# A change to a kernel

A Trainium2 kernel in raw Bass. Each change is traced through the code before it is run; then its result is given, and at the end why.

## The inputs

From the reference program:

~~~python
D_MODEL = 1024
BATCH = 1
SEQ = 256
DEPTH = 1
EPS = 1e-6
POOL_WINDOWS = (2, 4, 8, 16)
N_POOL_GROUPS = len(POOL_WINDOWS)
POOL_WIDTH = D_MODEL // 2
POOL_GC = POOL_WIDTH // N_POOL_GROUPS
HEAD_DIM = 64
N_Q_HEADS = (D_MODEL // 2) // HEAD_DIM
N_KV_HEADS = 2
GROUP = N_Q_HEADS // N_KV_HEADS
ATTN_WIDTH = N_Q_HEADS * HEAD_DIM
KV_WIDTH = N_KV_HEADS * HEAD_DIM
WINDOW = 128
BLOCK = 128
NEG_INF = -1e30
ROPE_THETA = 500000.0
ROT_DIM = HEAD_DIM // 4
N_BRANCHES = 2
GATE_WIDTH = N_BRANCHES * D_MODEL
IN_SPLITS = (POOL_WIDTH, POOL_WIDTH + ATTN_WIDTH, POOL_WIDTH + ATTN_WIDTH + KV_WIDTH,
             POOL_WIDTH + ATTN_WIDTH + 2 * KV_WIDTH)
IN_WIDTH = POOL_WIDTH + ATTN_WIDTH + 2 * KV_WIDTH + GATE_WIDTH
D_FF = 4 * D_MODEL
DEPTH_2 = 2
GRID_W = 64
CTX_LEN = 256
N_MIXERS = 3
FFN_HIDDEN = -(-8 * D_MODEL // (3 * 256)) * 256
CONV_WIDTH = 3
MLA_HEADS = D_MODEL // 64
MLA_Q_LORA = 3 * D_MODEL // 4
MLA_KV_LORA = D_MODEL // 4
MLA_NOPE = 64
MLA_ROPE = 32
def setup_inputs(seed=0):
    out = dict(first_inputs(seed))
    for name, value in second_inputs(seed + 1).items():
        if name != "x":
            out[name + "_2"] = value
    return out
def setup_inputs(seed=0):
    import zlib
    import numpy as np
    out = dict(_drawn_inputs(seed))
    spreads = {}
    factors = {'b_in': 3.151,
     'attn_sinks': 4.764,
     'ctx_2': 24.871,
     'norm_mix_g_2': 6.808,
     'norm_ffn_g_2': 64.0,
     'conv_b_2': 64.0,
     'mla_q_norm_g_2': 64.0,
     'mla_w_q_up_2': 10.459,
     'mla_kv_norm_g_2': 64.0,
     'mla_qn_nope_g_2': 64.0,
     'mla_qn_rope_g_2': 64.0,
     'mla_kn_nope_g_2': 64.0,
     'mla_kn_rope_g_2': 64.0,
     'c_ctx_2': 3.572,
     'mla_w_in_2': 2.849,
     'mla_w_kv_up_2': 2.822,
     'mla_w_out_2': 2.831}
    for name, (base, spread) in spreads.items():
        noise = np.random.default_rng([zlib.crc32(name.encode()), seed]).standard_normal(out[name].shape)
        drawn = base * np.exp(spread * noise) if base else spread * noise
        out[name] = jnp.asarray(drawn.astype(out[name].dtype))
    for name, factor in factors.items():
        out[name] = (out[name] * factor).astype(out[name].dtype)
    return out
~~~

## The kernel

This version passes the check below. Parts that the changes do not touch are left out, as marked.

~~~python
import contextlib
from collections import Counter
import concourse.bass as bass
import numpy as np
from concourse import mybir
P = 128
D = 1024
KT = D // P
SEQ = 256
NT = SEQ // P
CHUNK = 4096
COLS = 512
EPS = 1e-6
ALIGN = 512
# ... lines 15 to 17 left out
HD = 64
# ... lines 19 to 24 left out
GH = 4
NOPE, ROPE, VD = 64, 32, 64
QK = NOPE + ROPE
QL, KVL = 768, 256
QKT, KVT = QL // P, KVL // P
MLA_W = (QL + KVL + ROPE) // 3
KEYS = 2 * SEQ
SECTIONS = (
    ("w_in", 2, 4096), ("w_kv", 1, 2048), ("w_gates", 4, 4096), ("w_branch", 4, 4096), ("w_out", 2, 4096), ("mod_scale", 2, 4096),
    ("mlp", 24, 4096), ("mod_gate0", 2, 4096), ("conv_in", 8, 3072), ("conv_out", 2, 4096),
    ("mod_gate1", 2, 4096), ("ffn0_first", 1, 4096), ("ffn0_half", 1, 2048), ("ffn0", 19, 4096),
    ("mod_gate2", 2, 4096), ("mla_in", 2, 4096), ("mod_gate3", 1, 4096), ("mla_q", 4, 2304), ("mla_kv", 4, 1024),
# ... lines 37 to 47 stand in the diff
    for i in range(1, 4):
        out += [weight("mlp", 6 * i + j) for j in (0, 2, 4, 5)]
    first = [mod("mod_gate0", 0), mod("mod_gate0", 1), mod("mlp", 1), mod("mlp", 3), mod("mlp", 7), mod("mlp", 9)]
    for f in range(KT):
# ... lines 52 to 78 stand in the diff
    _at += _n
NCOL = _at
ROW_NAMES = (("sinks", HEADS), ("qn_nope", NOPE), ("qn_rope", ROPE), ("kn_nope", NOPE), ("kn_rope", ROPE))
ROW, _at = {}, 0
# ... lines 83 to 95 left out
    def at(self, name, back=0):
        value = self.n[name] - back
        assert value >= 0, name
        if self.turn is not None and self.per.get(name):
            assert value > 0, name
            return self.turn * self.per[name] + value
        return value
    def step(self, name, k=1):
        self.n[name] += k
        return self.at(name)
# ... lines 106 to 115 left out
def build(nc, a, out):
# ... lines 117 to 119 left out
    def at(name, shape, offset, dtype=f32):
        return nc.alloc_sbuf_tensor_at(name, shape, dtype, offset=base + offset)
    K = 1024
    raw = at("raw", [P, 2, CHUNK], 0)
# ... lines 124 to 129 left out
    XN0 = 136 * K
# ... lines 131 to 140 left out
    cond = at("cond", [P, KT, 38], M1)
# ... lines 142 to 145 left out
    mod_col = at("mod_col", [P, 64, 2], M1 + 6 * K + 64)
    stat = at("stat", [P, 160], M1 + 6 * K + 64 + 512)
    coef = at("coef", [P, 4, KT, 2], M1 + 6 * K + 64 + 512 + 640)
    PH = -(-(M1 + 6 * K + 64 + 512 + 640 + 256) // ALIGN) * ALIGN
# ... lines 150 to 170 left out
    mlp = at("mlp", [P, NT, D], PH + 24 * K)
# ... lines 172 to 177 left out
    z_pad = at("z_pad", [P, 2, SEQ + 2], XN0 + 2 * K)
    conv_y = at("conv_y", [P, 2, SEQ], XN0 + 4 * K + 64)
    conv_m = at("conv_m", [P, 2, 2, SEQ], XN0 + 6 * K + 64)
    h2_hi = at("h2_hi", [P, 4, 2, SEQ], PH + 16 * K, f32r)
    h2_lo = at("h2_lo", [P, 4, 2, SEQ], PH + 24 * K, f32r)
# ... lines 183 to 188 stand in the diff
    kvl_lo = at("kvl_lo", [P, KVT, KEYS], PH + 32 * K, f32r)
    q_nat = at("q_nat", [P, NT, QL], PH + 36 * K)
    kv_nat = at("kv_nat", [P, 2 * NT, KVL], PH + 42 * K)
    pe = at("pe", [P, 2 * NT, ROPE], PH + 46 * K)
    pe_t = at("pe_t", [P, 2 * NT, ROPE], PH + 46 * K + 512)
# ... lines 194 to 216 left out
    def col(name, j, n=1):
        return cols[:, COL[name] + j:COL[name] + j + n]
    def row(name, n):
        return rows[:, ROW[name]:ROW[name] + n]
    def table(name, n, parts=P, j=0):
        return tab[0:parts, TAB[name] + j:TAB[name] + j + n]
    ident = table("ident", P)
    SS, RT, RS = 0, 16, 32
# ... lines 225 to 230 stand in the diff
    small = nc.alloc_psum_tensor("small", [P, COLS], f32)
    S = nc.alloc_semaphore
    loaded = [S("loaded0"), S("loaded1")]
    first_half_loaded = S("first_half_loaded")
# ... lines 235 to 243 left out
    gate_bias_loaded = S("gate_bias_loaded")
    out_done = S("out_done")
    gemm_done = S("gemm_done")
    gemm_read = S("gemm_read")
    tr_done = S("tr_done")
# ... lines 249 to 254 stand in the diff
    cond_zero = S("cond_zero")
    cond_ready = S("cond_ready")
    sel_ready = S("sel_ready")
    ss_done = S("ss_done")
# ... lines 259 to 263 left out
    x_ready = S("x_ready")
# ... lines 265 to 303 left out
        half = width // 2
        return [(h * half, (h + 1) * half) for h in range(2)]
    with nc.Block() as block:
        @block.sync
        def _(sp):
# ... lines 309 to 316 stand in the diff
                first, second = (a["mla_in"][c].rearrange("p (k n) -> p k n", k=KT) for c in range(2))
                dst = raw[:, slot, 0:KT * MLA_W].rearrange("p (k n) -> p k n", k=KT)
                if i == 0:
                    sp.dma_start(dst, first[:, :, 0:MLA_W]).then_inc(loaded[slot], 16)
                elif i == 1:
                    cut = COLS - MLA_W
                    sp.dma_start(dst[:, :, 0:cut], first[:, :, MLA_W:COLS]).then_inc(loaded[slot], 16)
                    sp.dma_start(dst[:, :, cut:MLA_W], second[:, :, 0:MLA_W - cut]).then_inc(rest_loaded[0], 16)
                else:
                    cut = MLA_W - ROPE
                    sp.dma_start(dst[:, :, 0:cut], second[:, :, COLS - cut:COLS]).then_inc(loaded[slot], 16)
                    sp.dma_start(dst[:, :, cut:MLA_W], a["w_pe"]).then_inc(rest_loaded[1], 16)
            for t in range(NT):
                sp.dma_start(x[:, t, :], a["x"][t * P:(t + 1) * P, :]).then_inc(x_loaded[t], 16)
            sp.dma_start(tab[:, :], a["tab"][:, 0:NTAB]).then_inc(const_loaded, 16)
            sp.dma_start(cols[:, :], a["cols"]).then_inc(const_loaded, 16)
            sp.dma_start(rows[:, :], a["rows"].rearrange("(o n) -> o n", o=1).to_broadcast([P, NROW])).then_inc(const_loaded, 16)
            for i, (section, k, width, _) in enumerate(STREAM):
# ... lines 335 to 337 left out
                elif i == 0:
                    half = width // 2
                    sp.dma_start(raw[:, 0, 0:half], a[section][k][:, 0:half]).then_inc(first_half_loaded, 16)
                    sp.dma_start(raw[:, 0, half:width], a[section][k][:, half:width]).then_inc(loaded[0], 16)
                else:
                    sp.dma_start(raw[:, i % 2, 0:width], a[section][k]).then_inc(loaded[i % 2], 16)
            for t in range(NT):
                sp.wait_ge(x_ready, X_UPDATES - NT + 1 + t)
                sp.dma_start(out[t * P:(t + 1) * P, :], x[:, t, :]).then_inc(out_done, 16)
            sp.wait_ge(out_done, 16 * NT)
        @block.gpsimd
        def _(pool):
            def gate_bias(g, slots):
                src = a["mod_gate_b"][2 * g:2 * g + 2, :].rearrange("(o a) n -> o (a n)", o=1).to_broadcast([P, D])
                for k in slots:
                    pool.dma_start(gate[:, k, :], src).then_inc(gate_bias_loaded, 16)
            pool.wait_ge(gemm_done, UNITS_BEFORE_CONV)
# ... lines 355 to 363 stand in the diff
                pool.wait_ge(pe_chain, n.step("chain"))
            every = [P, 2 * NT, ROPE]
            pool.wait_ge(pe_rstd, 1)
            chained(pool.tensor_tensor(pe[:, :, :], pe[:, :, :],
                                       stat[:, RS + 8:RS + 12].rearrange("p (t o) -> p t o", o=1).to_broadcast(every), ALU.mult))
# ... lines 369 to 381 left out
            for tt in range(2 * NT):
                last = pool.tensor_copy(kg[:, tt, :, NOPE:QK], pe[:, tt:tt + 1, :].to_broadcast([P, GH, ROPE]))
            last.then_inc(pe_in_keys, 1)
            def turned_queries(g, t):
# ... lines 386 to 394 left out
                pool.tensor_tensor(src, src, tmp, ALU.add).then_inc(q_rotated, 1)
            def late_keys(g):
                pool.wait_ge(keys_recip, g + 1)
                for tt in range(NT, 2 * NT):
                    k = kg[:, tt, :, 0:NOPE]
                    rstd = stat[:, GQ + NT * GH + GH * tt:GQ + NT * GH + GH * tt + GH].rearrange("p (a o) -> p a o", o=1)
                    pool.tensor_tensor(k, k, rstd.to_broadcast([P, GH, NOPE]), ALU.mult).then_inc(late_keys_ready, 1)
# ... lines 402 to 409 left out
        def _(te):
            n = Count()
            def chunk():
# ... lines 413 to 415 left out
            def split_half(back):
                te.wait_ge(lo_ready, 2 * n.at("chunk") - back)
# ... lines 418 to 429 left out
            def product(dst, terms, second=None, also=None, before_last=None):
                for j, ((sh, sl), (mh, ml)) in enumerate(terms):
# ... lines 432 to 439 left out
                    last = te.matmul(dst, sl, mh, start=False, stop=(j == len(terms) - 1))
                return last
            def product_parts(stationary, second=None):
                b = unit()
                for j, (sh, sl) in enumerate(stationary):
# ... lines 445 to 447 left out
                    last = te.matmul(b[:, 0:SEQ], sl, act_hi[:, 0, j, :], start=False, stop=(j == len(stationary) - 1))
                last.then_inc(gemm_done, 1)
# ... lines 450 to 452 left out
            def turn(pieces):
# ... lines 454 to 456 left out
                dst = turned[(n.n["tr"] - 1) % 2]
                for j, src in enumerate(pieces):
                    m = src.shape[-1]
                    last = te.transpose(dst[0:m, j * P:(j + 1) * P], src, ident)
                last.then_inc(tr_done, 1)
# ... lines 462 to 465 left out
            def mod_product(j, of):
                m = n.step("mod")
                at, slot = MOD_AT[m - 1] // 2, MOD_AT[m - 1] % 2
                te.wait_ge(loaded[slot], 16 * (at + 1))
                if m == 1:
                    te.wait_ge(cond_ready, 1)
                if j == 0 and n.n["batch"]:
                    te.wait_ge(mod_row_ready, n.at("batch"))
                if j == of - 1:
                    n.step("batch")
                for k in range(KT):
                    q = 32 * (k % 4)
                    last = te.matmul(mod_ps[q:q + 32, :], cond[:, k, 6 - 2 * j:38 - 2 * j], raw[:, slot, k * COLS:(k + 1) * COLS],
                                     start=(j == 0 and k < 4), stop=(j == of - 1 and k >= 4))
                last.then_inc(mod_done, 1)
            def small_bank():
                n.step("small")
                if n.n["small"] > 1:
                    te.wait_ge(small_read, n.at("small", 1))
            def mod_turn():
                te.wait_ge(mod_row_ready, n.at("batch"))
                turn([mod_row[:, b * P:(b + 1) * P] for b in range(4)])
            def gate_rows(batch, half, q):
                te.wait_ge(sel_ready, 1)
# ... lines 490 to 495 stand in the diff
            for k, width in enumerate((COLS, COLS, 256)):
                s = chunk()
                for t in range(NT):
# ... lines 499 to 501 left out
                    product(b[:, 0:width], [(act_rows(t, k), weights(s, k * width, (k + 1) * width)) for k in range(KT)],
                            second=0 if width < COLS else 4 if t == 0 else None).then_inc(gemm_done, 1)
            te.wait_ge(gemm_read, n.at("unit"))
            for pair in range(2):
                b = unit()
                for g in (2 * pair, 2 * pair + 1):
# ... lines 508 to 510 left out
                    last = te.matmul(b[:, d0 + P:d0 + 2 * P], proj[:, 1, c0:c0 + P], pool_m[:, g, 2, :], start=False, stop=True)
                last.then_inc(gemm_done, 1)
            def rows_chunk():
                s = chunk()
                for t in range(NT):
                    b = unit()
                    product(b[:, :], [(act_rows(t, k), weights(s, k * COLS, (k + 1) * COLS)) for k in range(KT)],
                            second=4 if t == 0 else None).then_inc(gemm_done, 1)
# ... lines 519 to 525 left out
            def scores(u):
# ... lines 527 to 529 left out
                for e in range(2):
                    last = te.matmul(b[:, e * nk:(e + 1) * nk], qT[:, 2 * p + e, t * P:(t + 1) * P], kT[:, p // 2, 0:nk],
                                     start=True, stop=True)
                last.then_inc(gemm_done, 1)
# ... lines 534 to 536 left out
            def values(u, tr):
# ... lines 538 to 541 left out
                for e in range(2):
                    for j in range(t + 1):
                        last = te.matmul(small[:, (2 * p + e) * HD:(2 * p + e + 1) * HD], pT[:, u % 2, e * (t + 1) + j, :],
                                         proj[:, j, V0 + (p // 2) * HD:V0 + (p // 2 + 1) * HD], start=(j == 0), stop=(j == t))
                last.then_inc(pv_done, 1)
# ... lines 547 to 557 left out
            for pair in range(2):
                b = unit()
                for g in (2 * pair, 2 * pair + 1):
                    last = te.matmul(b[:, (g % 2) * SEQ:(g % 2 + 1) * SEQ], w_pool[:, g, :], diff[:, g, :], start=True, stop=True)
# ... lines 562 to 689 left out
            def gate_up(apart=False):
                s = chunk()
                for f in range(2):
                    for part in range(2):
# ... lines 694 to 700 left out
                        else:
                            product(b[:, :].rearrange("p (s t) -> p s t", s=2), [(cols_of[k], moving(k)) for k in range(KT)],
                                    second=half).then_inc(gemm_done, 1)
# ... lines 704 to 712 left out
            def down0(s, kts, cb, tt):
                b = unit()
                q, t = tt // NT, slice((tt % NT) * P, (tt % NT + 1) * P)
                product(b[:, :], [((h2_hi[:, k, q, t], h2_lo[:, k, q, t]),
                                   weights(s, (kts * cb + k) * COLS, (kts * cb + k + 1) * COLS)) for k in range(kts)],
                        second=0 if cb == 1 and tt == 0 else None,
                        before_last=last_feature if cb == tt == 0 else None).then_inc(gemm_done, 1)
            def down0_all(kts=4):
                features(kts)
                s = chunk()
                for cb in range(2):
                    for tt in range(2 * NT):
                        down0(s, kts, cb, tt)
# ... lines 726 to 740 stand in the diff
            features(4)
            s = chunk()
            def down0_rows(tt):
                down0(s, 4, 0, tt)
                down0(s, 4, 1, tt)
            norm_both(down0_rows, False)
            def latent(c, s, tt, split_at=None):
                b = unit()
                first = 0 if tt < NT else MLA_W - KVL - ROPE
                product(b[:, first:MLA_W], [(act_rows(tt, k), weights(s, k * MLA_W + first, (k + 1) * MLA_W)) for k in range(KT)],
                        second=split_at).then_inc(gemm_done, 1)
            s_kv = chunk()
# ... lines 753 to 774 stand in the diff
            held = {}
            projected = []
            def project(j):
                if j in (0, NT):
                    held["slot"] = chunk()
# ... lines 780 to 787 left out
                if j < NT:
                    t = slice(j * P, (j + 1) * P)
                    last = product(b[:, 0:GH * QK], [((ql_hi[:, k, t], ql_lo[:, k, t]), weights(s, k * GH * QK, (k + 1) * GH * QK))
                                                     for k in range(QKT)], second=3 if j == 0 else None)
                else:
                    t = slice((j - NT) * P, (j - NT + 1) * P)
                    last = product(b[:, :], [((kvl_hi[:, k, t], kvl_lo[:, k, t]), weights(s, k * COLS, (k + 1) * COLS))
                                             for k in range(KVT)], second=1 if j == NT else None)
                last.then_inc(gemm_done, 1)
# ... lines 797 to 799 left out
            def mla_values(g, pair, dst, tr):
                t, p = pair // 2, pair % 2
                te.wait_ge(tr_read, tr)
                for j in range(4):
                    for e in range(2):
                        last = te.matmul(dst[VD * e:VD * (e + 1), p * SEQ + t * P:p * SEQ + (t + 1) * P], v_of[g % 2][:, j, 2 * p + e, :],
                                         prT[:, (2 * pair + e) % 4, j, :], start=(j == 0), stop=(j == 3))
                last.then_inc(pv_done, 1)
            def spread_sums(g, t, dst):
                te.wait_ge(diag_ready, 2 * g + t + 1)
                for p in range(2):
                    for e in range(2):
                        last = te.matmul(dst[VD * e:VD * (e + 1), p * SEQ + t * P:p * SEQ + (t + 1) * P], ones[:, :], diag[:, 2 * p + e, :],
                                         start=True, stop=True)
                last.then_inc(spread_done, 1)
# ... lines 815 to 869 left out
            def o_rows(first=False):
                s = chunk()
                for t in range(NT):
# ... lines 873 to 875 left out
                    product(b[:, :], [((o_hi[:, k, q], o_lo[:, (k + 2) % KT, q]), weights(s, k * COLS, (k + 1) * COLS)) for k in range(KT)],
                            second=4 if t == 0 else None).then_inc(gemm_done, 1)
# ... lines 878 to 889 left out
            def down1(p, kts, since):
                te.wait_ge(hidden_ready, n.at("hidden", since))
                s = chunk()
                for t in range(NT):
                    for cb in range(2):
                        b = unit()
                        product(b[:, :], [((h3_hi[:, p, k, t * P:(t + 1) * P], h3_lo[:, p, k, t * P:(t + 1) * P]),
                                           weights(s, (kts * cb + k) * COLS, (kts * cb + k + 1) * COLS)) for k in range(kts)],
                                second=0 if cb == 1 and t == 0 else None).then_inc(gemm_done, 1)
# ... lines 899 to 904 left out
            with n.loop(te, 2, chunk=6, unit=24, hidden=8):
                group1(1)
                group1(0)
# ... lines 908 to 914 stand in the diff
            def split(width=CHUNK, rest=None, halves=(0, 1)):
                if 0 in halves:
                    n.step("split")
# ... lines 918 to 925 left out
                act.wait_ge(first_half_loaded if c == 1 else loaded[at % 2], turns)
# ... lines 927 to 930 left out
                for first, end in [halves_of(width)[k] for k in halves]:
                    if c == 1 and first:
                        act.wait_ge(loaded[0], turns)
                    part = slice(first, end)
                    act.activation(w_hi[:, s, part], raw[:, at % 2, part], ACT.Copy).then_inc(hi_ready, 1)
            def fetch_root_table():
                act.activation(stat[:, UNREAD:UNREAD + 1], stat[:, EPSC:EPSC + 1], ACT.Sqrt)
            def roots(sources, width):
                for src, junk, k in sources:
                    if n.n["ss"]:
                        act.wait_ge(ss_done, n.at("ss"))
                    act.activation(junk, src, ACT.Square, accum_out=stat[:, SS + k:SS + k + 1]).then_inc(ss_done, 1)
# ... lines 943 to 947 left out
            def rows_out(dst, src, k):
                act.wait_ge(rstd_ready, n.step("rstd"))
                act.activation(dst, src, ACT.Copy, scale=stat[:, RS + k:RS + k + 1]).then_inc(xn_ready, 1)
# ... lines 951 to 959 left out
            def plain_hi(dst):
# ... lines 961 to 964 left out
                act.activation(dst, turned[k][:, 0:width].rearrange("p (a b) -> p a b", a=dst.shape[1]), ACT.Copy).then_inc(tr_hi, 1)
            def act_dst(hi, q, half, t):
                return hi[:, q, 4 * half:4 * half + 4, t * P:(t + 1) * P]
            def mod_copy(mods):
                n.step("batch")
                if n.n["batch"] > 1:
                    act.wait_ge(tr_done, n.at("mod_turned"))
                    if n.n["gate_rows"]:
                        act.wait_ge(small_done, n.at("gate_rows"))
                act.wait_ge(mod_done, n.step("mod", mods))
                act.activation(mod_row[:, :], mod_ps[:, :], ACT.Copy).then_inc(mod_row_ready, 1)
            def mod_turned():
                n.n["mod_turned"] = n.step("tr")
# ... lines 978 to 1138 left out
            def norm_both(ahead):
                def root(tt):
                    act.wait_ge(x_ready, n.step("x"))
# ... lines 1142 to 1155 left out
                scaled_hi([act_dst(act_hi, 1, half, 0) for half in range(2)])
                if ahead:
                    split(KT * MLA_W)
                scaled_hi([act_dst(act_hi, 1, half, 1) for half in range(2)])
# ... lines 1160 to 1169 stand in the diff
                    b = bank[(2 * f) % 4]
                    act.activation(silu[:, f, :], b[:, :], ACT.Silu).then_inc(silu_ready, 1)
                    n.step("unit")
# ... lines 1173 to 1187 stand in the diff
            silu_chunk(2)
            fetch_root_table()
            split(KT * MLA_W, 1)
            n.step("unit", 8)
# ... lines 1192 to 1199 stand in the diff
            act.wait_ge(pe_sum, 1)
            act.activation(stat[:, RT + 8:RT + 12], stat[:, SS + 8:SS + 12], ACT.Sqrt, bias=stat[:, EPSC:EPSC + 1],
                           scale=1.0 / ROPE).then_inc(pe_root, 1)
            for tt in range(2 * NT):
# ... lines 1204 to 1344 left out
        def _(ve):
            n = Count()
            def chained(ins):
                ins.then_inc(dve_chain, 1)
                ve.wait_ge(dve_chain, n.step("chain"))
# ... lines 1350 to 1372 left out
            def scaled_rows(items, after_first=None):
# ... lines 1374 to 1379 left out
                for gain, shift, hi, lo in items:
# ... lines 1381 to 1384 left out
                    dst = scaled[:, k, 0:m * w].rearrange("p (a b) -> p a b", a=m)
# ... lines 1386 to 1388 left out
                    if shift is None:
                        last = ve.tensor_tensor(dst, src, gain.to_broadcast([P, m, w]), ALU.mult)
                    else:
                        for j in range(m):
                            last = ve.tensor_scalar(dst[:, j, :], src[:, j, :], gain[:, j, :], shift[:, j, :], ALU.mult, ALU.add)
                    last.then_inc(tr_read, 1)
# ... lines 1395 to 1409 left out
            def gain_cols(name, j, m):
                return col(name, j, m).rearrange("p (a o) -> p a o", o=1)
            def gained(name, t):
                return [(gain_cols(name, 4 * half, 4), None, act_dst(act_hi, 0, half, t), act_dst(act_lo, 0, half, t)) for half in range(2)]
# ... lines 1414 to 1422 stand in the diff
                ve.tensor_reduce(fold[:, :, :], src, AX.X, ALU.add).then_inc(tr_read, 1)
                ve.wait_ge(tr_read, n.at("tr"))
                at = 16 * batch
                dst = mod_col[:, at:at + 16, :].rearrange("p (j b) s -> p b j s", b=4)
                bias = col("mod_b", at, 16).rearrange("p (j b o) -> p b j o", b=4, o=1).to_broadcast([P, 4, 4, 2])
                chained(ve.tensor_tensor(dst, fold[:, :, :].rearrange("p b (j s) -> p b j s", s=2), bias, ALU.add))
# ... lines 1429 to 1437 stand in the diff
                chained(ve.scalar_tensor_tensor(src, src, stat[:, RS + t:RS + t + 1], g[:, :], ALU.mult, ALU.mult))
                ve.tensor_tensor(x[:, t, :], x[:, t, :], src, ALU.add).then_inc(x_ready, 1)
                n.step("x")
            ve.memset(cond[:, :, :], 0.0).then_inc(cond_zero, 1)
# ... lines 1442 to 1450 left out
            ve.tensor_copy(sel[:, :, :], sel_vec[:, :].rearrange("p (r o) -> p r o", o=1).to_broadcast([P, 4, P])).then_inc(sel_ready, 1)
            for k, (c0, width) in enumerate(((0, COLS), (Q0, COLS), (K0, 256))):
# ... lines 1453 to 1455 left out
                for t in range(NT):
                    b = unit()
                    ve.tensor_tensor(proj[:, t, c0:c0 + width], b[:, 0:width], proj[:, 1, c0:c0 + width], ALU.add).then_inc(gemm_read, 1)
# ... lines 1459 to 1461 left out
            for t in range(NT):
# ... lines 1463 to 1466 left out
                for j, (src, by) in enumerate(((lo, c), (hi, s), (hi, c), (lo, s))):
                    last = ve.tensor_tensor(rope_t[:, j, t, :, :], src, by, ALU.mult)
                chained(last)
                ve.tensor_tensor(lo, rope_t[:, 0, t, :, :], rope_t[:, 1, t, :, :], ALU.subtract)
                last = ve.tensor_tensor(hi, rope_t[:, 2, t, :, :], rope_t[:, 3, t, :, :], ALU.add)
            last.then_inc(rope_ready, 1)
            def gates_bias(k):
                split()
                for t in range(NT):
                    b = unit()
                    g = slice(G0 + k * COLS, G0 + (k + 1) * COLS)
                    ve.tensor_tensor(proj[:, t, g], b[:, :], proj[:, 1, g], ALU.add).then_inc(gemm_read, 1)
# ... lines 1479 to 1634 left out
            for f in range(KT):
# ... lines 1636 to 1639 left out
                ve.tensor_tensor(z_pad[:, :, 1:SEQ + 1], c_sb[:, :, :], b[:, :].rearrange("p (s t) -> p s t", s=2),
                                 ALU.mult).then_inc(gemm_read, 1)
# ... lines 1642 to 1649 left out
                ve.tensor_tensor(conv_m[:, f % 2, :, :], conv_y[:, :, :], b[:, :].rearrange("p (s t) -> p s t", s=2),
                                 ALU.mult).then_inc(gemm_read, 1)
# ... lines 1652 to 1660 left out
            def add_gated(tt, cb, g, last):
# ... lines 1662 to 1664 left out
                ve.tensor_tensor(gated[:, k, :], b[:, :], gate[:, g, cb * COLS:(cb + 1) * COLS], ALU.mult).then_inc(gemm_read, 1)
                ve.wait_ge(gemm_read, n.at("unit"))
                ins = ve.tensor_tensor(r, r, gated[:, k, :], ALU.add)
                if last:
                    ins.then_inc(x_ready, 1)
# ... lines 1670 to 1675 left out
            def norm_both(add, c, layer, gain, shift_at, ahead):
                coefs(c, gain, layer, shift_at + 8)
                def summed(tt):
                    ve.wait_ge(norm_ready, n.at("norm"))
                    add(tt)
                    ve.wait_ge(x_ready, n.step("x"))
# ... lines 1682 to 1692 left out
                recips([3])
                for t in range(NT):
                    scaled_rows(modulated(c, shift_at, 1, t))
# ... lines 1696 to 1704 stand in the diff
                    n.step("unit")
                    b = unit()
                    ve.wait_ge(silu_ready, n.step("silu"))
                    ve.tensor_tensor(h2[:, f, :], silu[:, f, :], b[:, :], ALU.mult).then_inc(gemm_read, 2)
                    ve.wait_ge(h_hi, 8 + n.step("hidden"))
# ... lines 1710 to 1731 stand in the diff
                for cb in range(2):
                    add_gated(tt, cb, tt // NT, cb == 1)
            ve.wait_ge(small_read, n.at("small"))
            norm_both(down_rows0, 2, 1, "norm_mix", 32, True)
            rest = QL - 2 * MLA_W
            def latent_kv(tt):
# ... lines 1738 to 1741 left out
                ve.tensor_copy(pe[:, tt, :], b[:, rest + KVL:MLA_W]).then_inc(gemm_read, 1)
            def latent_q(c, t):
                b = unit()
                ve.tensor_copy(q_nat[:, t, c * MLA_W:(c + 1) * MLA_W], b[:, 0:MLA_W]).then_inc(gemm_read, 1)
# ... lines 1746 to 1754 left out
            ve.tensor_reduce(stat[:, SS + 8:SS + 12], pe_t[:, :, :], AX.X, ALU.add).then_inc(pe_sum, 1)
# ... lines 1756 to 1784 left out
            QH, KH = NT * GH, 2 * NT * GH
# ... lines 1786 to 1843 left out
            def attend_group(g, width=WQ):
                following = g < MH // GH - 1
                every, second = slice(0, SEQ), slice(P, SEQ)
# ... lines 1847 to 1900 left out
            chained(ve.reciprocal(stat[:, GQ:GQ + QH], stat[:, GQ:GQ + QH]))
            normalise_queries(0)
            split(WQ)
            for g in range(MH // GH):
# ... lines 1905 to 1911 stand in the diff
                for t in range(NT):
                    add_gated(t, cb, 0, cb == 1)
                    if cb and t == 0:
                        recips([0])
            ve.wait_ge(x_ready, n.step("x", 2))
            scaled_rows(modulated(3, 48, 0, 0) + modulated(3, 48, 0, 1), after_first=lambda: recips([1]))
            def hidden_chunk1(p, k):
                split()
                for f in range(2):
# ... lines 1921 to 1925 left out
                    ve.tensor_tensor(h3[:, k, f, :], silu3[:, f, :], h3[:, k, f, :], ALU.mult).then_inc(h_ready, 1)
# ... lines 1927 to 1945 left out
            down1(width=2048)
            down1(final=True)
def _rows_first(w, kts):
# ... lines 1949 to 1954 stand in the diff
def _tables():
    ident = np.eye(P, dtype=np.float32)
    rel = np.arange(P)[:, None] + P - np.arange(2 * P)[None, :]
    mask = np.where((rel >= 0) & (rel < P), 0.0, -1e30).astype(np.float32)
# ... lines 1959 to 1982 left out
def kernel(**inputs):
    import concourse.bacc as bacc
    from concourse.bass_utils import run_bass_kernel_spmd
    v = {name: np.asarray(value) for name, value in inputs.items()}
    def columns(vec):
# ... lines 1988 to 1996 stand in the diff
    for i in range(4):
        d = down[i * D:(i + 1) * D]
        mlp += [up[2 * i], mod_cols[4 + 2 * i], up[2 * i + 1], mod_cols[5 + 2 * i], _rows_first(d[:, 0:COLS], KT), _rows_first(d[:, COLS:D], KT)]
    conv = v["conv_w_in_2"][0].reshape(D, 3, KT, P)
# ... lines 2001 to 2012 left out
    mla_in = v["mla_w_in_2"][0]
# ... lines 2014 to 2025 left out
    arrays = {}
    for name, n, width in SECTIONS:
        arrays[name] = np.stack(stream[name])
        assert arrays[name].shape == (n, P, width), (name, arrays[name].shape)
    arrays["x"] = v["x"][0]
    arrays["ctx"] = v["ctx_2"][0]
    arrays["cols"] = np.concatenate(
# ... lines 2033 to 2039 stand in the diff
    arrays["pool_m"] = _pool_matrices()
    arrays["w_pool"] = v["w_pool"][0]
    arrays["b_in"] = v["b_in"][0]
    arrays["g_mix_post"] = v["g_mix_post"][0]
# ... lines 2044 to 2056 left out
~~~

## The check

Each version is built for the chip and then run in the instruction-level simulator with its race detector on. The run must end, and the outputs must be finite and agree with the reference within bounds. A version can fail by a data race, a semaphore race, a deadlock, NaN or inf, wrong values, a read of memory that it has not written, or a refusal by the build. The simulator fills memory that was never written with NaN and refuses most reads of bytes that still belong to an earlier tile. The race detector takes semaphore waits and drains, with what follows from them, as order. Queue order serves between TensorE's matmuls and transposes, except in the row-tile case below; on another engine it does not order a compute instruction's write after an earlier compute instruction's read, whatever the distance. It also counts as data races, when nothing orders them, two engines on one PSUM bank and 32-partition quadrant, reads included; two matmuls from different row tiles of one tiling mode into one bank and quadrant; and two Pool instructions in which different Q7 cores both read or both write the same 16 partitions, the cores being counted from each operand's start partition. A wait on an engine's compute instruction covers its earlier compute instructions. Most reads of SBUF or PSUM bytes last written under another tensor's name are refused, padding included.

## Change 1, to the kernel above

~~~diff
--- before.py
+++ after.py
@@ -37,11 +37,14 @@
     ("mod_gate3_half", 1, 4096), ("mla_out", 2, 4096),
     ("ffn1", 16, 4096), ("ffn1_half", 1, 2048),
 )
+WEIGHT, PRODUCT, SUMMED = range(3)
 def _stream():
     def weight(section, i, width=CHUNK):
-        return (section, i, width, False)
+        return (section, i, width, WEIGHT)
     def mod(section, i):
-        return (section, i, CHUNK, True)
+        return (section, i, CHUNK, PRODUCT)
+    def summed(section, i):
+        return (section, i, CHUNK, SUMMED)
     out = [weight("w_in", 0), weight("w_in", 1), weight("w_kv", 0, 2048)] + [weight("w_gates", i) for i in range(4)]
     out += [weight("w_branch", 0), mod("w_branch", 1), weight("w_branch", 2), mod("w_branch", 3), weight("w_out", 0), weight("w_out", 1)]
     out += [mod("mod_scale", 0), weight("mlp", 0), mod("mod_scale", 1)] + [weight("mlp", j) for j in (2, 4, 5)]
@@ -52,27 +55,31 @@
         out += [weight("conv_in", f, 3072)] + first[f:f + 1]
     out += [weight("conv_out", 0), weight("conv_out", 1)]
     out += [weight("ffn0_first", 0), mod("mod_gate1", 0), weight("ffn0_half", 0, 2048), mod("mod_gate1", 1)]
-    second = [mod("mlp", 13), mod("mlp", 15), mod("mlp", 19), mod("mlp", 21)] + [mod("ffn0", 4 * i + 1) for i in range(4)]
-    second += [mod("mod_gate2", 0), mod("mod_gate2", 1), mod("mod_gate3", 0), mod("mod_gate3_half", 0)]
-    for i in range(4):
-        for j, at in enumerate((0, 2, 3)):
-            out += [weight("ffn0", 4 * i + at), second[3 * i + j]]
-    out += [weight("ffn0", i) for i in (16, 17, 18)] + [weight("mla_in", i, KT * MLA_W) for i in (2, 0, 1)]
+    second = [summed("mlp", 13), summed("mlp", 15), None, summed("mlp", 19), summed("mlp", 21)] + [summed("ffn0", 4 * i + 1) for i in range(4)]
+    second += [summed("mod_gate2", 0), summed("mod_gate2", 1), summed("mod_gate3", 0), summed("mod_gate3_half", 0)]
+    weights0 = [4 * i + at for i in range(4) for at in (0, 2, 3)] + [16, 17, 18]
+    for j, at in enumerate(weights0):
+        out += [weight("ffn0", at)] + [c for c in second[j:j + 1] if c]
+    out += [weight("mla_in", i, KT * MLA_W) for i in (2, 0, 1)]
     out += [weight("mla_kv", 0, KVT * COLS), weight("mla_q", 0, QKT * GH * QK)]
     for g in range(1, MH // GH):
         out += [weight("mla_q", g, QKT * GH * QK), weight("mla_kv", g, KVT * COLS)]
     out += [weight("mla_out", 0), weight("mla_out", 1)] + [weight("ffn1", i) for i in range(16)] + [weight("ffn1_half", 0, 2048)]
     return out
 STREAM = _stream()
-WEIGHT_AT = [i for i, c in enumerate(STREAM) if not c[3]]
-MOD_AT = [i for i, c in enumerate(STREAM) if c[3]]
+WEIGHT_AT = [i for i, c in enumerate(STREAM) if c[3] == WEIGHT]
+MOD_AT = [i for i, c in enumerate(STREAM) if c[3] == PRODUCT]
+SUM_AT = [i for i, c in enumerate(STREAM) if c[3] == SUMMED]
+BOTH_CONDS = 4
+def sums_through(chunks):
+    return 4 * chunks + 4 * min(chunks, BOTH_CONDS)
 WEIGHTS = len(WEIGHT_AT)
 X_UPDATES = 16
 UNITS_BEFORE_CONV = 2 * 3 + 2 + 2 * 4 + 8 + 2 + 8 + 4 + 4 * 12
 UNITS_BEFORE_MLA = 218
 COL_NAMES = (("g_mix", KT), ("g_mlp", KT), ("pool_scale", 4), ("norm_mix", 2 * KT), ("norm_ffn", 2 * KT),
              ("q_norm", QKT), ("kv_norm", KVT), ("conv_k0", KT), ("conv_k1", KT), ("conv_k2", KT), ("conv_b", KT),
-             ("cond", 2 * KT), ("mod_b", 64))
+             ("cond", 2 * KT), ("mod_b", 64), ("gate_b", 2 * KT))
 COL, _at = {}, 0
 for _name, _n in COL_NAMES:
     COL[_name] = _at
@@ -183,6 +190,8 @@
     silu = at("silu", [P, 2, COLS], PH + 32 * K)
     h2 = at("h2", [P, 2, COLS], PH + 36 * K)
     gated = at("gated", [P, 2, COLS], XN0 + 8 * K)
+    cond_rows = at("cond_rows", [P, 2, D], PH + 40 * K)
+    summand = at("summand", [P, 2, D], XN0)
     ql_hi = at("ql_hi", [P, QKT, SEQ], PH + 16 * K, f32r)
     ql_lo = at("ql_lo", [P, QKT, SEQ], PH + 22 * K, f32r)
     kvl_hi = at("kvl_hi", [P, KVT, KEYS], PH + 28 * K, f32r)
@@ -225,6 +234,7 @@
     NM, LS, ES, RD = 48, 64, 80, 96
     MX, NSINK, EPSC, UNREAD = 112, 120, 128, 132
     GQ = 0
+    GATE_COLS = 136
     bank = [nc.alloc_psum_tensor(f"bank{i}", [P, COLS], f32) for i in range(4)]
     turned = [nc.alloc_psum_tensor(f"turned{i}", [P, COLS], f32) for i in range(2)]
     mod_ps = nc.alloc_psum_tensor("mod_ps", [P, COLS], f32)
@@ -249,6 +259,10 @@
     tr_read = S("tr_read")
     tr_hi = S("tr_hi")
     mod_done = S("mod_done")
+    mod_summed = S("mod_summed")
+    cond_rows_loaded = S("cond_rows_loaded")
+    cond_rows_ready = S("cond_rows_ready")
+    gate_cols_ready = S("gate_cols_ready")
     mod_row_ready = S("mod_row_ready")
     small_done = S("small_done")
     small_read = S("small_read")
@@ -309,8 +323,10 @@
             def slot_free(at):
                 if at < 2:
                     return
-                if STREAM[at - 2][3]:
+                if STREAM[at - 2][3] == PRODUCT:
                     sp.wait_ge(mod_done, MOD_AT.index(at - 2) + 1)
+                elif STREAM[at - 2][3] == SUMMED:
+                    sp.wait_ge(mod_summed, sums_through(SUM_AT.index(at - 2) + 1))
                 else:
                     sp.wait_ge(lo_ready, 2 * (WEIGHT_AT.index(at - 2) + 1))
             def load_mla_in(i, slot):
@@ -355,9 +371,8 @@
             gate_bias(0, (0, 1))
             pool.wait_ge(x_ready, 8)
             gate_bias(1, (0, 1))
-            pool.wait_ge(x_ready, 12)
-            gate_bias(2, (0,))
-            gate_bias(3, (1,))
+            pool.dma_start(cond_rows[:, :, :].rearrange("p s n -> p (s n)"),
+                           a["cond_rows"].rearrange("(o n) -> o n", o=1).to_broadcast([P, 2 * D])).then_inc(cond_rows_loaded, 16)
             n = Count()
             def chained(ins):
                 ins.then_inc(pe_chain, 1)
@@ -490,6 +505,13 @@
                 te.wait_ge(mod_row_ready, batch)
                 small_bank()
                 te.matmul(small[:, :], sel[:, 2 * half + q, :], mod_row[:, :], start=True, stop=True).then_inc(small_done, 1)
+            def gate_cols_rows(g, half):
+                te.wait_ge(gate_cols_ready, 1)
+                small_bank()
+                for b in range(4):
+                    j = GATE_COLS + KT * g + 4 * half + b
+                    last = te.transpose(small[:, b * P:(b + 1) * P], stat[:, j:j + 1].to_broadcast([P, P]), ident)
+                last.then_inc(small_done, 1)
             te.wait_ge(const_loaded, 16 * 3)
             turn_rows(0)
             turn_rows(1)
@@ -726,15 +748,8 @@
             gate_up(apart=True)
             down0_all(2)
             for i in range(4):
-                mod_product((3 * i) % 4 if i < 3 else 1, 4 if i < 3 else 2)
                 gate_up()
-                if i == 1:
-                    mod_turn()
-                mod_product((3 * i + 1) % 4 if i < 3 else 0, 4 if i < 3 else 2)
                 gate_up()
-                if i == 2:
-                    mod_turn()
-                mod_product((3 * i + 2) % 4 if i < 2 else 0 if i == 2 else 1, 4 if i < 2 else 2)
                 down0_all()
             gate_up()
             gate_up()
@@ -753,22 +768,22 @@
             for t in range(NT):
                 latent(2, s_kv, t, 4 if t == 0 else None)
                 turn_rows(t)
-            gate_rows(7, 0, 0)
+            gate_cols_rows(0, 0)
             s_q0 = chunk()
             latent(0, s_q0, 0, 4)
             te.wait_ge(norm_ready, n.step("norm", 4))
             latent(2, s_kv, NT)
-            gate_rows(7, 1, 0)
+            gate_cols_rows(0, 1)
             latent(2, s_kv, NT + 1)
             latent(0, s_q0, 1)
             s_q1 = chunk()
             latent(1, s_q1, 0, 4)
-            gate_rows(8, 0, 0)
+            gate_cols_rows(1, 0)
             for q in range(2):
                 te.wait_ge(xn_ready, n.step("xn", 2))
                 turn([kv_nat[:, 2 * q + t, k * P:(k + 1) * P] for k in range(KVT) for t in range(NT)])
             latent(1, s_q1, 1)
-            gate_rows(8, 1, 0)
+            gate_cols_rows(1, 1)
             te.wait_ge(norm_ready, n.step("norm", 2))
             te.wait_ge(gemm_read, n.at("unit"))
             assert n.n["unit"] == UNITS_BEFORE_MLA, n.n["unit"]
@@ -908,7 +923,7 @@
             gate_up1()
             down1(0, 4, 2)
             down1(1, 2, 0)
-            assert n.n["chunk"] == WEIGHTS and n.n["mod"] == len(MOD_AT) and n.n["batch"] == 8
+            assert n.n["chunk"] == WEIGHTS and n.n["mod"] == len(MOD_AT) and n.n["batch"] == 4
         @block.scalar
         def _(act):
             n = Count()
@@ -1160,10 +1175,8 @@
             norm_both(False)
             mod_copy(2)
             n.step("gate_rows", 4)
-            def silu_chunk(first, width=CHUNK, mods=0):
+            def silu_chunk(first, width=CHUNK):
                 split(width)
-                if mods:
-                    mod_copy(mods)
                 for f in range(2):
                     n.step("unit")
                     act.wait_ge(gemm_done, n.at("unit"))
@@ -1173,15 +1186,13 @@
                     act.wait_ge(gemm_read, n.at("unit"))
                     act.activation(h2_hi[:, first + f, :, :], h2[:, f, :].rearrange("p (s t) -> p s t", s=2), ACT.Copy).then_inc(h_hi, 1)
             silu_chunk(0, width=2048)
+            act.wait_ge(cond_rows_loaded, 16)
+            act.activation(cond_rows[:, :, :], cond_rows[:, :, :], ACT.Silu).then_inc(cond_rows_ready, 1)
             split()
             n.step("unit", 8)
             for i in range(4):
-                silu_chunk(0, mods=4 if i == 1 else 2 if i == 3 else 0)
-                if i == 1:
-                    mod_turned()
-                silu_chunk(2, mods=4 if i == 2 else 0)
-                if i == 2:
-                    mod_turned()
+                silu_chunk(0)
+                silu_chunk(2)
                 split()
                 n.step("unit", 8)
             silu_chunk(0)
@@ -1192,8 +1203,6 @@
             norm_both(True)
             n.step("unit", 5)
             split(KT * MLA_W, 0)
-            n.step("gate_rows", 2)
-            mod_copy(2)
             act.wait_ge(tr_done, n.at("tr"))
             act.wait_ge(gemm_read, n.at("unit"))
             roots([(kv_nat[:, tt, :], scaled[:, 0, 0:KVL], 4 + tt) for tt in range(2 * NT)], KVL)
@@ -1414,9 +1423,34 @@
             def modulated(c, shift_at, q, t):
                 return [(coef[:, c, 4 * half:4 * half + 4, q:q + 1], mod_col[:, shift_at + 4 * half:shift_at + 4 * half + 4, q:q + 1],
                          act_dst(act_hi, q, half, t), act_dst(act_lo, q, half, t)) for half in range(2)]
-            def coefs(c, name, layer, scale_at):
-                chained(ve.scalar_tensor_tensor(coef[:, c, :, :], mod_col[:, scale_at:scale_at + KT, :], 1.0,
-                                                gain_cols(name, layer * KT, KT).to_broadcast([P, KT, 2]), ALU.add, ALU.mult))
+            def coefs(c, name, layer, scale_at, conds=2):
+                chained(ve.scalar_tensor_tensor(coef[:, c, :, 0:conds], mod_col[:, scale_at:scale_at + KT, 0:conds], 1.0,
+                                                gain_cols(name, layer * KT, KT).to_broadcast([P, KT, conds]), ALU.add, ALU.mult))
+            def mod_sums(i, blocks):
+                at = SUM_AT[i]
+                if 0 in blocks:
+                    ve.wait_ge(cond_rows_ready, 1)
+                    ve.wait_ge(loaded[at % 2], 16 * (at // 2 + 1))
+                for b in blocks:
+                    rows_of = raw[:, at % 2, b * D:(b + 1) * D]
+                    for s in range(2 if i < BOTH_CONDS else 1):
+                        if i < 8:
+                            total = mod_col[:, 32 + 4 * i + b, s:s + 1]
+                        else:
+                            total = stat[:, GATE_COLS + 4 * (i - 8) + b:GATE_COLS + 4 * (i - 8) + b + 1]
+                        m = n.step("summed")
+                        if m > 2:
+                            ve.wait_ge(mod_summed, m - 2)
+                        ve.scalar_tensor_tensor(summand[:, m % 2, :], rows_of, 1.0, cond_rows[:, s, :], ALU.mult, ALU.mult,
+                                                accum_out=total).then_inc(mod_summed, 1)
+            def mod_bias(at, chunks, conds):
+                ve.wait_ge(mod_summed, sums_through(chunks))
+                dst = mod_col[:, at:at + 16, 0:conds]
+                chained(ve.tensor_tensor(dst, dst, gain_cols("mod_b", at, 16).to_broadcast([P, 16, conds]), ALU.add))
+            def gate_cols():
+                ve.wait_ge(mod_summed, sums_through(12))
+                every = stat[:, GATE_COLS:GATE_COLS + 2 * KT]
+                ve.tensor_tensor(every, every, col("gate_b", 0, 2 * KT), ALU.add).then_inc(gate_cols_ready, 1)
             def mod_read(batch):
                 ve.wait_ge(tr_done, n.step("tr"))
                 src = turned[(n.n["tr"] - 1) % 2][:, :].rearrange("p (b g r) -> p b r g", b=4, g=4)[:, :, 0:8, :]
@@ -1429,9 +1463,12 @@
             def gate_read(g, half, k):
                 n.step("small")
                 ve.wait_ge(small_done, n.step("mod_small"))
-                ve.wait_ge(gate_bias_loaded, 32 * (min(g, 2) + 1))
                 dst = gate[:, k, half * COLS:(half + 1) * COLS]
-                ve.tensor_tensor(dst, small[:, :], dst, ALU.add).then_inc(small_read, 1)
+                if g < 2:
+                    ve.wait_ge(gate_bias_loaded, 32 * (g + 1))
+                    ve.tensor_tensor(dst, small[:, :], dst, ALU.add).then_inc(small_read, 1)
+                else:
+                    ve.tensor_copy(dst, small[:, :]).then_inc(small_read, 1)
             def post_norm(src, g, t):
                 recips([t])
                 ve.wait_ge(rstd_ready, n.at("rstd"))
@@ -1696,9 +1733,11 @@
                     if ahead and t == 0:
                         split(KT * MLA_W)
             norm_both(lambda tt: add_gated(tt, 1, tt // NT, True), 1, 0, "norm_ffn", 16, False)
-            def hidden_chunk(first, width=CHUNK, gates=False):
+            def hidden_chunk(first, width=CHUNK, gates=False, sums=None):
                 split(width)
                 for f in range(2):
+                    if sums is not None:
+                        mod_sums(sums, range(2 * f, 2 * f + 2))
                     if gates:
                         gate_read(1, f, 0)
                         gate_read(1, f, 1)
@@ -1710,22 +1749,26 @@
                     k = first + f
                     ve.tensor_tensor(h2_lo[:, k, :, :], h2[:, f, :].rearrange("p (s t) -> p s t", s=2), h2_hi[:, k, :, :].bitcast(f32),
                                      ALU.subtract).then_inc(h_lo, 1)
-            def down_gated():
+            def down_gated(sums=None):
                 split()
                 for cb in range(2):
                     for tt in range(2 * NT):
                         add_gated(tt, cb, tt // NT, False)
+                        if sums is not None and tt % 2:
+                            mod_sums(sums, range(2 * cb + tt // 2, 2 * cb + tt // 2 + 1))
             hidden_chunk(0, 2048, True)
             down_gated()
             for i in range(4):
-                hidden_chunk(0)
+                first = max(3 * i - 1, 0)
+                hidden_chunk(0, sums=first)
+                hidden_chunk(2, sums=first + 1)
+                down_gated(first + 2 if i else None)
                 if i == 1:
-                    mod_read(2)
-                hidden_chunk(2)
-                if i == 2:
-                    mod_read(3)
-                down_gated()
-            hidden_chunk(0)
+                    mod_bias(32, 4, 2)
+                if i == 3:
+                    mod_bias(48, 8, 1)
+            hidden_chunk(0, sums=11)
+            gate_cols()
             hidden_chunk(2)
             split(KT * MLA_W)
             def down_rows0(tt):
@@ -1905,7 +1948,7 @@
                 attend_group(g, width=CHUNK if g == 2 else WQ)
             split()
             rotation(4)
-            coefs(3, "norm_ffn", 1, 56)
+            coefs(3, "norm_ffn", 1, 56, 1)
             for cb in range(2):
                 if cb:
                     split()
@@ -1949,6 +1992,8 @@
     return w.reshape(kts, P, w.shape[1]).transpose(1, 0, 2).reshape(P, -1)
 def _blocks(w):
     return [_rows_first(w[:, c:c + COLS], KT) for c in range(0, w.shape[1], COLS)]
+def _columns_first(w):
+    return w.T.reshape(4, P, D).transpose(1, 0, 2).reshape(P, -1)
 def _down(w):
     kts = w.shape[0] // P
     return w.reshape(kts, P, 2, COLS).transpose(1, 2, 0, 3).reshape(P, -1)
@@ -1988,9 +2033,10 @@
         return vec.reshape(-1, P).T
     mod_w, mod_b = v["mod_w_2"], v["mod_b_2"]
     kinds = (0, 1, 3, 4)
-    mod_cols = [_rows_first(mod_w[l][:, k * D + h * COLS:k * D + (h + 1) * COLS], KT) for l in range(2) for k in kinds for h in range(2)]
+    laid = (lambda w: _rows_first(w, KT), _columns_first)
+    mod_cols = [laid[l](mod_w[l][:, k * D + h * COLS:k * D + (h + 1) * COLS]) for l in range(2) for k in kinds for h in range(2)]
     gates = [(l, k) for l in range(2) for k in (2, 5)]
-    mod_gates = [[_rows_first(mod_w[l][:, k * D + h * COLS:k * D + (h + 1) * COLS], KT) for h in range(2)] for l, k in gates]
+    mod_gates = [[laid[l](mod_w[l][:, k * D + h * COLS:k * D + (h + 1) * COLS]) for h in range(2)] for l, k in gates]
     w_in = v["w_in"][0]
     mlp = []
     up, down = _blocks(v["w_up"][0]), v["w_down"][0]
@@ -2033,7 +2079,9 @@
         [columns(v[k]) for k in ("g_mix_pre", "g_mlp_pre", "pool_scale", "norm_mix_g_2", "norm_ffn_g_2", "mla_q_norm_g_2", "mla_kv_norm_g_2")]
         + [columns(v["conv_k_2"][0, j]) for j in range(3)] + [columns(v["conv_b_2"])]
         + [np.stack([columns(v["c_2"]), columns(v["c_ctx_2"])], axis=2).reshape(P, 2 * KT)]
-        + [columns(mod_b[l, k * D:(k + 1) * D]) for l in range(2) for k in kinds], axis=1)
+        + [columns(mod_b[l, k * D:(k + 1) * D]) for l in range(2) for k in kinds]
+        + [columns(mod_b[1, k * D:(k + 1) * D]) for k in (2, 5)], axis=1)
+    arrays["cond_rows"] = np.concatenate([v["c_2"].reshape(-1), v["c_ctx_2"].reshape(-1)])
     arrays["rows"] = np.concatenate([v[k].reshape(-1) for k in (
         "attn_sinks", "mla_qn_nope_g_2", "mla_qn_rope_g_2", "mla_kn_nope_g_2", "mla_kn_rope_g_2")])
     arrays["mask"], arrays["tab"] = _tables()
~~~

### Trace

1. The hunks in order.
 - The stream gains a third kind, SUMMED, with `SUM_AT` and `sums_through`. Twelve chunks move to it, `None` stands at index 2, and `cols` gains 16 columns.
 - New buffers are `cond_rows` at PH+40K (8 KiB) and `summand` at XN0 (8 KiB). `stat` columns 136..151 are taken, and four semaphores are added.
 - SP's `slot_free` gains a `mod_summed` wait. Pool drops two gate bias loads and the wait `x_ready, 12`, and loads `cond_rows`.
 - TensorE loses 12 `mod_product` and two `mod_turn`; four `gate_rows` become `gate_cols_rows` into `small`.
 - ScalarE loses mod copies and applies Silu to `cond_rows`.
 - VectorE gains `mod_sums`, `mod_bias` and `gate_cols`, and a copy form of `gate_read`.
 - The host lays layer 1's modulation weights with `_columns_first` and adds `gate_b` and `cond_rows`.

2. Do stream and consumer agree? `weights0` has 15 entries: 0,2,3,4,6,7,8,10,11,12,14,15,16,17,18. Sums 0 and 1 follow the first two, none the third, then 2,3,4 / 5,6,7 / 8,9,10, and 11 follows weight 16. VectorE's `first = max(3 * i - 1, 0)` gives 0,1 at i=0; 2,3,4 at i=1; 8,9,10 at i=3; then `hidden_chunk(0, sums=11)`. Both orders match. The section was 24+3 chunks and is 15+12, so parity and the later `mla_in` slots stay.

3. Can the loads block? Call weight 0 position a. The splits run one weight ahead: the earlier `down_gated()` splits weight 0. At i=0 `hidden_chunk(0)` splits weight 2 (a+2), whose slot held weight 0, already split; S0 is a+1. S1 at a+3 needs S0's sums, issued before. The next call splits weight 3 at a+4, then runs S1, and `down_gated` splits weight 4 at a+5, whose slot held S1. Middle: S2 is a+6, weight 6 is a+7, S3 is a+8 after S2. Last: weight 17 is split, then S11 runs. SP never needs a sum that VectorE has placed behind the load it is waiting for, so no cycle appears here.

4. Semaphore numbers. Chunks 0..3 give 8 increments each and 4..11 give 4: 32, 48, 64 in all at 4, 8 and 12 chunks. `sums_through(4)=32`, `(8)=48`, `(12)=64`. SP waits on these before it overwrites `raw`, and the only reader of those chunks is VectorE. The `loaded` wait, `16 * (at // 2 + 1)`, sits on block 0, and in `down_gated` blocks run 0,1,2,3 from tt=1,3 of each cb. One engine makes all `mod_summed` increments.

5. Is `summand` safe? m=1 uses slot 1, m=2 slot 0, m=3 slot 1 after `mod_summed >= 1`; m=64 waits 62. It is never read. XN0 to XN0+8K ends where `gated` begins. Earlier names there (`z_pad`, `conv_y`, `conv_m`) belong to the conv. Declarations near XN0 are partly left out; whatever is transposed from there is behind the `tr_done` waits that precede the feed-forward. Later ScalarE writers wait `x_ready`, which VectorE raises after `gate_cols`' wait for 64. Ordered.

6. Is `cond_rows` free? It covers PH+40K..48K: the tail of `q_nat` (36..42K), `kv_nat` (42..46K), `pe`, `pe_t`. `silu` and `h2` end at 40K. Pool issues the load after `x_ready, 8`, which follows the last conv-out unit. ScalarE waits 16, writes it in place, and VectorE waits `cond_rows_ready`. VectorE rewrites `q_nat`, `kv_nat` and `pe` after waiting for all 64 sums, so the write-after-read has a wait, and those names are written before they are read. The older users of 40..48K are in left-out lines and are not guessed at.

7. Values. `_columns_first` takes [1024,512] to partition p, block b = column 128b+p with 1024 inputs; `rows_of` is exactly that block. The sum goes to `mod_col[32+4i+b]`, the same j*128+p order as `columns(mod_b)`. mlp 13, 15, 19, 21 are `mod_cols[8..11]`, so shift is 32 and scale 40. The second condition is summed only for i<4; layer 1's second modulation uses q=0 and `coefs(..., 56, 1)` reads only column 0. No unwritten `mod_col` entry is read. Whether `accum_out` replaces its target is a builder matter; the kernel's Square activations use it as a plain sum.

8. Legality. The product takes two SBUF inputs, both from partition 0, in fp32. `gate_cols_rows` transposes a broadcast column: out[m,n] = stat[n], so every row holds the gate. Output is fp32 in four 128-column parts of one bank, and the inputs wait for `gate_cols_ready`. Index 136+8g+4·half+b reaches 151 of 160; the printed constants end at `UNREAD` 132. A step of 0 on a TensorE operand is not spoken against by the Trainium skill; its weight-step remark for fast load allows -1,023 to 1,024, and that excludes fp32 anyway.

9. Do the removed waits open a race? The copy into `gate` loses `gate_bias_loaded`, which stood between VectorE's old reads of `gate` and this write. The Trainium skill's VectorE page does not make queue order enough. But each read has `.then_inc(gemm_read, 1)` followed by `ve.wait_ge(gemm_read, n.at("unit"))`, so the earlier reads are waited for. `g < 2` keeps thresholds 32 and 64, which two loads per gate meet.

10. Counts. TensorE drops two `mod_turn`, ScalarE two `mod_turned`, VectorE two `mod_read` with their `tr_read` increments, so `tr` falls by 2 everywhere and parity holds. Products left are 4+6+2=12 chunks, which make 4 batches (4, 4, 2, 2), as asserted.

11. That last sum needs correction in its terms: two in `w_branch`, two in `mod_scale`, then `mod_gate0` with mlp 1,3,7,9 (six), then two in `mod_gate1`. The four batches are those of 4, 4, 2 and 2. `small` keeps four fills and four reads, and ScalarE's lost `mod_copy(2)` stood before waits on `tr_done` and `gemm_read` that still cover the `scaled` write.

12. Weighing. No printed line yields a fault. The riskiest new access is the rewriting of the `cond_rows` bytes and the gate slots; `ve.wait_ge(mod_summed, sums_through(12))` and the `gemm_read` wait close them. What remains open is the left-out declarations around PH+40K and XN0 and the broadcast transpose. The forecast is a pass.

Verdict before the run: it passes the check (chance of passing: 77 in 100).

### Result

The version passed the check.

## Why change 1 passed

A near version failed with a data race:

~~~text
RaceCondition: Single-core race (core 0)
WRITE(summand_103) without proper synchronization with prior op WRITE(summand_103) which is DVE instruction #497, but this WRITE is only synchronized with DVE instructions through #493.
[cut]
~~~

From that version to this one:

~~~diff
--- before.py
+++ after.py
@@ -71,4 +71,7 @@
 MOD_AT = [i for i, c in enumerate(STREAM) if c[3] == PRODUCT]
 SUM_AT = [i for i, c in enumerate(STREAM) if c[3] == SUMMED]
+BOTH_CONDS = 4
+def sums_through(chunks):
+    return 4 * chunks + 4 * min(chunks, BOTH_CONDS)
 WEIGHTS = len(WEIGHT_AT)
 X_UPDATES = 16
@@ -189,5 +192,5 @@
     gated = at("gated", [P, 2, COLS], XN0 + 8 * K)
     cond_rows = at("cond_rows", [P, 2, D], PH + 40 * K)
-    summand = at("summand", [P, D], XN0)
+    summand = at("summand", [P, 2, D], XN0)
     ql_hi = at("ql_hi", [P, QKT, SEQ], PH + 16 * K, f32r)
     ql_lo = at("ql_lo", [P, QKT, SEQ], PH + 22 * K, f32r)
@@ -324,5 +327,5 @@
                     sp.wait_ge(mod_done, MOD_AT.index(at - 2) + 1)
                 elif STREAM[at - 2][3] == SUMMED:
-                    sp.wait_ge(mod_summed, SUM_AT.index(at - 2) + 1)
+                    sp.wait_ge(mod_summed, sums_through(SUM_AT.index(at - 2) + 1))
                 else:
                     sp.wait_ge(lo_ready, 2 * (WEIGHT_AT.index(at - 2) + 1))
@@ -1431,18 +1434,20 @@
                 for b in blocks:
                     rows_of = raw[:, at % 2, b * D:(b + 1) * D]
-                    for s in range(2 if i < 4 else 1):
+                    for s in range(2 if i < BOTH_CONDS else 1):
                         if i < 8:
                             total = mod_col[:, 32 + 4 * i + b, s:s + 1]
                         else:
                             total = stat[:, GATE_COLS + 4 * (i - 8) + b:GATE_COLS + 4 * (i - 8) + b + 1]
-                        last = ve.scalar_tensor_tensor(summand[:, :], rows_of, 1.0, cond_rows[:, s, :], ALU.mult, ALU.mult, accum_out=total)
-                if 3 in blocks:
-                    last.then_inc(mod_summed, 1)
+                        m = n.step("summed")
+                        if m > 2:
+                            ve.wait_ge(mod_summed, m - 2)
+                        ve.scalar_tensor_tensor(summand[:, m % 2, :], rows_of, 1.0, cond_rows[:, s, :], ALU.mult, ALU.mult,
+                                                accum_out=total).then_inc(mod_summed, 1)
             def mod_bias(at, chunks, conds):
-                ve.wait_ge(mod_summed, chunks)
+                ve.wait_ge(mod_summed, sums_through(chunks))
                 dst = mod_col[:, at:at + 16, 0:conds]
                 chained(ve.tensor_tensor(dst, dst, gain_cols("mod_b", at, 16).to_broadcast([P, 16, conds]), ALU.add))
             def gate_cols():
-                ve.wait_ge(mod_summed, 12)
+                ve.wait_ge(mod_summed, sums_through(12))
                 every = stat[:, GATE_COLS:GATE_COLS + 2 * KT]
                 ve.tensor_tensor(every, every, col("gate_b", 0, 2 * KT), ALU.add).then_inc(gate_cols_ready, 1)
~~~

The place most easily broken is `summand`, a buffer nobody reads but that 64 sums write. In the near version it was one `[P, D]` buffer; `last.then_inc(mod_summed, 1)` ran only after block 3, and no wait stood between neighbouring sums of one `mod_sums` call. The message reports a `WRITE(summand_103)` not ordered after DVE instruction #497, synchronized only through #493. The pair is likely two sums of one `mod_sums` call; the message does not name the second.

The rule comes from the message and the check's text: a second VectorE write to the same bytes needs a wait or an explicit drain, and queue order does not serve. The Trainium skill's VectorE page likewise says the pipeline flush is no data-visibility fence, though it measures reads after writes.

Here every sum increments `mod_summed`, slots alternate by `m % 2`, and `ve.wait_ge(mod_summed, m - 2)` covers the last writer of that slot: sum 3 waits for 1, sum 64 for 62. Since the semaphore now counts sums, `sums_through` restates every threshold: 32, 48 and 64 after 4, 8 and 12 chunks, SP's slot wait included. Whether the near version would harm a chip was not run; the bytes raced over are never read.

The trace in hindsight. Step 5 decided it: it traced the `summand` slots, found the `m - 2` wait and ran it at sums 3 and 64. Step 4 supplied the matching thresholds 32, 48 and 64, and they recount. Step 6 rested on left-out lines for the older users of PH+40K, step 5 for what else lies at XN0, and step 8 left the broadcast operand of the transpose open. The pass settles these for the build and the simulator only; the chip was not run.

To carry over. When a repeated VectorE instruction writes a scratch output that nobody reads, check that each rewrite of those bytes waits for the previous writer or follows an explicit drain, and that every threshold on the semaphore follows when its increment moves from once per chunk to once per instruction.
